# A change to a kernel

A Trainium2 kernel in raw Bass. Each change is traced through the code before it is run; then its result is given, and at the end why.

## The inputs

From the reference program:

~~~python
D_MODEL = 2048
BATCH = 1
SEQ = 512
DEPTH = 1
CTX_LEN = 256
GRID_W = 64
N_DIR = 2
D_MIX = D_MODEL
SSD_WIDTH = D_MIX // 2
GDN_WIDTH = D_MIX - SSD_WIDTH
SSD_HEAD_DIM = 64
SSD_HEADS = SSD_WIDTH // SSD_HEAD_DIM
SSD_GROUPS = 2
SSD_HEADS_PER_GROUP = SSD_HEADS // SSD_GROUPS
SSD_STATE = 128
SSD_CONV_DIM = SSD_WIDTH + 2 * SSD_GROUPS * SSD_STATE
GDN_HEAD_DIM = 128
GDN_HEADS = GDN_WIDTH // GDN_HEAD_DIM
GDN_CONV_DIM = 3 * GDN_WIDTH
CONV_K = 5
CHUNK = 128
EPS = 1e-6
OFF_XBC = D_MIX
OFF_DT = OFF_XBC + SSD_CONV_DIM
OFF_QKV = OFF_DT + N_DIR * SSD_HEADS
OFF_BETA = OFF_QKV + GDN_CONV_DIM
OFF_ALPHA = OFF_BETA + N_DIR * GDN_HEADS
IN_DIM = OFF_ALPHA + N_DIR * GDN_HEADS
DEPTH_2 = 2
PLE_DIM = 256
N_EVEN = (DEPTH_2 + 1) // 2
N_ODD = DEPTH_2 // 2
CHUNK_2 = 64
CONV_W = 4
A_DK = 128
A_WIDTH = D_MODEL // 2
A_HEADS = A_WIDTH // A_DK
A_DV = A_WIDTH // A_HEADS
A_QK = A_HEADS * A_DK
B_WIDTH = D_MODEL // 2
B_BLOCK = 128
B_BLOCKS = B_WIDTH // B_BLOCK
LRU_C = 8.0
def setup_inputs(seed=0):
    out = dict(first_inputs(seed))
    for name, value in second_inputs(seed + 1).items():
        if name != "x":
            out[name + "_2"] = value
    return out
def setup_inputs(seed=0):
    import zlib
    import numpy as np
    out = dict(_drawn_inputs(seed))
    spreads = {}
    factors = {'ctx': 3.457,
     'c_ctx': 4.806,
     'b_ada': 4.068,
     'post_norm_w': 3.183,
     'conv_ssd_b': 6.318,
     'ssd_d': 4.496,
     'ssd_norm_w': 3.596,
     'gdn_norm_w': 6.105,
     'e_norm_2': 4.794,
     'a_lb_logits_2': 8.0,
     'a_norm_2': 8.0,
     'b_conv_b_2': 3.45,
     'b_b_r_2': 8.0,
     'b_b_i_2': 5.551,
     'o_norm_2': 6.565,
     'c_conv_b_2': 200.0,
     'c_b_i_2': 64.0,
     'c_norm_2': 30.631,
     'ple_norm_2': 39.088,
     'final_norm_2': 20.534}
    for name, (base, spread) in spreads.items():
        noise = np.random.default_rng([zlib.crc32(name.encode()), seed]).standard_normal(out[name].shape)
        drawn = base * np.exp(spread * noise) if base else spread * noise
        out[name] = jnp.asarray(drawn.astype(out[name].dtype))
    for name, factor in factors.items():
        out[name] = (out[name] * factor).astype(out[name].dtype)
    return out
~~~

## The kernel

This version passes the check below. Parts that the changes do not touch are left out, as marked.

~~~python
from contextlib import ExitStack
import numpy as np
import concourse.bass as bass
from concourse import mybir
F32 = mybir.dt.float32
F32R = mybir.dt.float32r
ALU = mybir.AluOpType
ACT = mybir.ActivationFunctionType
AX = mybir.AxisListType
EXP_LN = "natural_log_exp_and_others"
P = 128
D = 2048
KD = D // P
# ... lines 14 to 23 left out
def stage(build):
    def run(nc, *args, **kwargs):
        before = nc.snapshot_sems()
# ... lines 27 to 77 left out
def gdn_stage(nc, consts, kq, kq_in, qkvT, tabs, cum_rows, gnorm, zT, yT, blocks_in, blocks_out, w_mix, y_ready, mix_part, kq_tile):
    ORDER = [list(range(CHUNKS)), [1, 0, 5, 4, 3, 2]]
    ident, ones, neg = consts["ident"], consts["ones"], consts["neg"]
    with ExitStack() as ctx:
        def sb(name, *shape):
            return ctx.enter_context(nc.sbuf_tensor("gdn_" + name, [P, *shape], F32))
        def sem(name):
            return nc.alloc_semaphore("gdn_" + name)
# ... lines 86 to 109 left out
        with ExitStack() as early:
            def split(part):
                return early.enter_context(nc.sbuf_tensor(f"mx_y_{part}", [P, MIX, LAT], F32R))
# ... lines 113 to 159 left out
        def _(sp):
            def load_kq(hd):
# ... lines 162 to 164 left out
                sp.dma_start(q_n[hd % 2][:], qkvT[hd, :, CTX:TOK]).then_inc(kq_in[hd % 2], 16)
                sp.dma_start(k_n[hd % 2][:], qkvT[hd + GDN_H]).then_inc(kq_in[hd % 2], 16)
# ... lines 167 to 505 left out
        def _(act):
# ... lines 507 to 509 left out
            def squares(hd):
                act.wait_ge(kq_in[hd % 2], 32 * (hd // 2 + 1))
# ... lines 512 to 715 left out
        def _(dve):
# ... lines 717 to 772 left out
            def steps(j, between):
                for n in range(CHUNKS):
                    for d in range(2):
# ... lines 776 to 795 left out
                        if n >= 4:
                            dve.wait_ge(o_ready, O_STEPS * j + 2 * (n - 2) + d + 1)
                            dve.wait_ge(o_set, O_STEPS * j + 4)
                            cols = slice((c - 2) * P, (c - 1) * P)
# ... lines 800 to 818 left out
            mix.split_low(dve, 1)
            split_y(range(2, MIX))
            mix.split_low(dve, mix.ring)
# ... lines 822 to 829 left out
            for j in range(PAIRS):
# ... lines 831 to 839 left out
                if not more:
                    tail.split_low(dve, len(tail.chunks))
# ... lines 842 to 854 left out
                if j == PAIRS - 2:
# ... lines 856 to 859 left out
                    tail.split_low(dve, 5)
                finish(j)
                if j == PAIRS - 2:
                    tail.split_low(dve, 6)
# ... lines 864 to 896 left out
def columns(cols, name, lo=0, n=None):
    for t, tile in enumerate(ROWS):
        at = 0
        for key, rows in tile:
            if key == name:
# ... lines 902 to 908 stand in the diff
    TILES = TOK // P
    RING, ROWS_IN = len(w), 4
    PIECES = KD // ROWS_IN
    GROUPS = [4, 0, 5, 1, 6, 2, 7, 3]
    SLOTS = 4
    x_ctx, x_lat = x
    regions = [(0, CTX, vec["gain_c"], vec["shift_c"]), (CTX, LAT, vec["gain_l"], vec["shift_l"])]
    with ExitStack() as ctx:
        def sb(name, *shape, dt=F32):
            return ctx.enter_context(nc.sbuf_tensor("mod_" + name, [P, *shape], dt))
        def sem(name):
            return nc.alloc_semaphore("mod_" + name)
        ident, ones = consts["ident"], consts["ones"]
        c_in, sel = sb("c_in", 2, KD), sb("sel", 2)
        eps = sb("eps", 1)
# ... lines 924 to 930 stand in the diff
        mod_p = ctx.enter_context(nc.psum_tensor("mod_p", [P, 2 * KD, 2], F32))
        cols_p = ctx.enter_context(nc.psum_tensor("mod_cols_p", [P, 4, P], F32))
        turned_rows = [mod_p[:, 0:GROUP, :], cols_p[:, 0, 0:2 * GROUP].rearrange("p (b t) -> p b t", t=2)]
        ident_in, others_in, rows_in, cleared = sem("ident_in"), sem("others_in"), sem("rows_in"), sem("cleared")
# ... lines 935 to 940 left out
        normed, hi_set, lo_set = sem("normed"), sem("hi_set"), sem("lo_set")
        gates_ready, rows_set, rows_turned = sem("gates_ready"), sem("rows_set"), sem("rows_turned")
        dve_n, act_n, vec_n = sem("dve_n"), sem("act_n"), sem("vec_n")
# ... lines 944 to 950 stand in the diff
        @block.sync
        def _(sp):
            sp.dma_start(ident[:], a["c_ident"]).then_inc(ident_in, 16)
            sp.dma_start(c_in[:, 0, :], a["c"].rearrange("b (p k) -> (b p) k", k=KD)).then_inc(c_loaded, 16)
            sp.dma_start(c_in[:, 1, :], a["c_ctx"].rearrange("(p k) -> p k", k=KD)).then_inc(c_loaded, 16)
            for m, g in enumerate(GROUPS):
# ... lines 957 to 970 left out
            for n in range(lead.RING):
                sp.wait_ge(piece_done, len(GROUPS) * PIECES - RING + 1 + n // 2)
# ... lines 973 to 976 left out
        def _(pe):
# ... lines 978 to 989 left out
            def product(m, between=lambda j: None):
# ... lines 991 to 994 left out
                for j in range(PIECES):
                    n = m * PIECES + j
                    pe.wait_ge(w_in[n % RING], 16 * (n // RING + 1))
                    for kk in range(ROWS_IN):
                        last = pe.matmul(acc[m % 2][kk * B32:(kk + 1) * B32, :], c_pad[:, j * ROWS_IN + kk, :], w[n % RING][:, kk, :],
# ... lines 1000 to 1002 left out
            def row_out(m):
# ... lines 1004 to 1010 left out
                for b in range(GROUP):
                    last = pe.matmul(turned_rows[m % 2][:, b, :], mod_row[:, b * P:(b + 1) * P], sel[:], start=True, stop=True)
                last.then_inc(row_turned, 1)
            def gates(ks):
                for k in ks:
                    pe.wait_ge(lo_set, k + 1)
                    for r, (t0_, n, _, _) in enumerate(regions):
                        out, (hi, lo) = gate_sums[r][0:GATES, 0:n], u[r]
                        pe.matmul(out, small_hi[:, k, :], hi[:, k, :], start=(k == 0), stop=False)
                        pe.matmul(out, small_hi[:, k, :], lo[:, k, :], start=False, stop=False)
                        last = pe.matmul(out, small_lo[:, k, :], hi[:, k, :], start=False, stop=(k == KD - 1))
                return last
            def project(ks):
                for k in ks:
                    c, kk = k // 4, k % 4
                    pe.wait_ge(lead.lo_set, lead.RING + c + 1)
                    pe.wait_ge(lo_set, k + 1)
                    if k == 0:
# ... lines 1029 to 1039 stand in the diff
                turn(i)
            product(0)
            turn(TILES - 2)
            row_out(0)
# ... lines 1044 to 1059 left out
            def between(gate_ks, project_ks):
                def step(j):
                    if gate_ks[j]:
                        gates(gate_ks[j])
                    project(project_ks[j])
# ... lines 1065 to 1068 left out
            row_out(4)
            product(5, between([(4, 5), (6, 7), (), ()], [(), (), (3,), ()]))
            row_out(5)
            product(6, between([()] * 4, [(4, 5), (6,), (7,), ()]))
# ... lines 1073 to 1079 stand in the diff
            last.then_inc(rows_turned, 1)
        @block.scalar
        def _(act):
            def square(i):
# ... lines 1084 to 1093 left out
            def high(ks):
                for k in ks:
                    act.wait_ge(vec_set, 2 * (k // GROUP) + 2)
                    act.wait_ge(normed, k + 1)
                    for (at, n, _, shift), (hi, _) in zip(regions, u):
                        ins = act.activation(hi[:, k, :], ring[:, k % SLOTS, at:at + n], ACT.Identity, bias=shift[:, k:k + 1])
# ... lines 1100 to 1136 left out
            high(range(0, GROUP))
            lead.split_high_early(act)
            row(3)
            high(range(GROUP, 2 * GROUP))
            row(4)
            row(5)
# ... lines 1143 to 1151 stand in the diff
            act.wait_ge(rows_turned, 1)
            act.activation(flat(raw[:]), gates_turned[:, 0:CHUNKS * GATES], ACT.Copy)
        @block.gpsimd
        def _(pool):
# ... lines 1156 to 1169 left out
        def _(dve):
# ... lines 1171 to 1205 left out
            def columns_of(m):
                g = GROUPS[m]
                blocks = slice(g * GROUP, (g + 1) * GROUP)
# ... lines 1209 to 1212 left out
                else:
                    here = slice(blocks.start - KD, blocks.stop - KD)
                    vec_link(dve.tensor_tensor(mod[:, blocks, :], turned_rows[m % 2], b_ada[:, blocks].unsqueeze(2)
                                               .to_broadcast([P, GROUP, 2]), ALU.add))
# ... lines 1217 to 1220 left out
            def first(ks):
                for k in ks:
                    if k >= SLOTS:
                        dve.wait_ge(lo_set, k - SLOTS + 1)
                    for (at, n, gain, _), part in zip(regions, x):
                        ins = dve.scalar_tensor_tensor(ring[:, k % SLOTS, at:at + n], part[:, k, :], gain[:, k:k + 1], x_inv[:, at:at + n],
                                                       ALU.mult, ALU.mult)
                    ins.then_inc(normed, 1)
            def low(ks):
                for k in ks:
                    dve.wait_ge(hi_set, k + 1)
                    for (at, n, _, shift), (hi, lo) in zip(regions, u):
                        ins = dve.scalar_tensor_tensor(lo[:, k, :], ring[:, k % SLOTS, at:at + n], shift[:, k:k + 1],
                                                       hi[:, k, :].bitcast(F32), ALU.add, ALU.subtract)
# ... lines 1235 to 1260 left out
            first(range(0, GROUP))
            low(range(0, 1))
            columns_of(2)
            low(range(1, GROUP))
            first(range(GROUP, 2 * GROUP))
# ... lines 1266 to 1276 stand in the diff
        self.consts, self.cols, self.c_act, self.post_gain = consts, cols, c_act, post_gain
        self.w_v = a["w_ada"].rearrange("l (p k) n -> (l p) k n", k=KD)
        self.groups = D // self.WIDE
        self.pieces = self.groups * KD // self.ROWS
        self.w = w
        self.acc = ctx.enter_context(nc.sbuf_tensor("gate_acc", [P, self.groups, self.WIDE], F32))
        self.w_in = [nc.alloc_semaphore(f"gate_w_in{i}") for i in range(2)]
        self.summed, self.ready, self.biased = (nc.alloc_semaphore("gate_" + n) for n in ("summed", "ready", "biased"))
# ... lines 1285 to 1315 left out
        last.then_inc(self.ready, 1)
    def finish(self, dve, bank):
        dve.wait_ge(self.ready, 1)
        dve.tensor_tensor(self.post_gain, bank[:, 0:KD], columns(self.cols, "b_ada")[:, 2 * KD:3 * KD], ALU.add).then_inc(self.biased, 1)
# ... lines 1320 to 1326 stand in the diff
        self.order = list(range(self.EARLY, self.EARLY + self.RING))
        self.w_in = [nc.alloc_semaphore(f"first_w_in{r}") for r in range(self.RING)]
        self.hi_set, self.lo_set = nc.alloc_semaphore("first_w_hi_set"), nc.alloc_semaphore("first_w_lo_set")
        self.done = nc.alloc_semaphore("first_chunk_done")
    def load_early(self, sp):
        for c in range(self.EARLY):
            sp.dma_start(self.early_w[c][:], self.chunk(c)).then_inc(self.w_in[c], 16)
    def split_high_early(self, act):
        for c in range(self.EARLY):
            act.wait_ge(self.w_in[c], 16)
            act.activation(self.early_hi[c][:], self.early_w[c][:], ACT.Copy).then_inc(self.hi_set, 1)
    def split_low_early(self, dve):
        dve.sem_inc(self.lo_set, self.RING)
        for c in range(self.EARLY):
            dve.wait_ge(self.hi_set, c + 1)
            dve.tensor_tensor(self.early_lo[c][:], self.early_w[c][:], self.early_hi[c][:].bitcast(F32), ALU.subtract
                              ).then_inc(self.lo_set, 1)
# ... lines 1344 to 1351 stand in the diff
    def split_low(self, dve, ns):
        for j in self.order[ns]:
            r = j % self.RING
            dve.wait_ge(self.hi_set, j + 1)
            dve.tensor_tensor(self.tiles[2][r][:], self.tiles[0][r][:], self.tiles[1][r][:].bitcast(F32), ALU.subtract
                              ).then_inc(self.lo_set, 1)
class ZLead:
    RING = 4
    def __init__(self, nc, owner, w):
        self.source = w.rearrange("(k p) n -> p k n", p=P)
        self.chunks = list(range(self.RING))
        self.w, self.w_hi, self.w_lo = ([owner.enter_context(nc.sbuf_tensor(f"z_{nm}{r}", [P, Projection.CHUNK], dt, side="right"))
                                         for r in self.chunks] for nm, dt in (("w", F32), ("w_hi", F32R), ("w_lo", F32R)))
        self.w_in = [nc.alloc_semaphore(f"z_w_in{r}") for r in self.chunks]
        self.hi_set, self.lo_set = nc.alloc_semaphore("z_hi_set"), nc.alloc_semaphore("z_lo_set")
# ... lines 1367 to 1369 left out
    def split_high(self, act):
        for r in self.chunks:
            act.wait_ge(self.w_in[r], 16)
            act.activation(self.w_hi[r][:], self.w[r][:], ACT.Copy).then_inc(self.hi_set, 1)
    def split_low(self, dve):
        for r in self.chunks:
            dve.wait_ge(self.hi_set, r + 1)
            dve.tensor_tensor(self.w_lo[r][:], self.w[r][:], self.w_hi[r][:].bitcast(F32), ALU.subtract).then_inc(self.lo_set, 1)
# ... lines 1378 to 1386 left out
def project_stage(nc, name, x, segments, lat0=0, kd=KD, x_from=None, reload=None, context=None, gate=None, lead=None, kept=None,
                  conv_tiles=None, following=None):
    has_ctx = lat0 > 0
    has_conv = any(s.kind in ("conv5", "conv4") for s in segments)
    C = min(4, kd)
    KC = kd // C
    R = C
# ... lines 1394 to 1397 left out
    with ExitStack() as ctx:
        def sb(nm, *shape, dt=F32):
            return ctx.enter_context(nc.sbuf_tensor(f"{name}_{nm}", [P, *shape], dt))
        def sem(nm):
            return nc.alloc_semaphore(f"{name}_{nm}")
        tokens = lat0 + LAT
        w, w_hi, w_lo = lead.tiles
        early = lead.lows
        out_b = [sb(f"out{b}", 2 if any(s.kind == "sig2" for s in segments) else 1, tokens) for b in range(2)]
        raw, mixed = conv_tiles
        banks = 2 if has_ctx or any(s.kind == "tok" for s in segments) else 1
        acc = [[[ctx.enter_context(nc.psum_tensor(f"{name}_acc{q}{i}{r}", [P, 512], F32)) for r in range(q == 0, banks)]
                for i in range(2)] for q in range(2)]
# ... lines 1411 to 1420 left out
        for g in segments:
            chunk0 = blocks_done // 2 * C
            plan.append(dict(
                hi=Sig(hi_s, 2 * C, chunk0), lo=Sig(lo_s, 2 * C, chunk0 + R), done=Sig(done_s, 2 * C, chunk0),
# ... lines 1425 to 1440 left out
        all_rounds = sum(g.rounds for g in segments)
        def gate_pieces(g, it):
            passed = sum(h.rounds for h in segments[:segments.index(g)]) + it + 1
            return -(-gate.pieces * passed // (all_rounds - 1))
        def rounds(eng, body):
            for g, pl in zip(segments, plan):
                last = g is segments[-1]
# ... lines 1448 to 1457 left out
        def _(sp):
            def body(g, pl, it, final):
                w_v = g.w.rearrange("(k p) n -> p k n", p=P)
                for j in range(2 * C):
                    q, c = j // C, j % C
                    if g is not segments[0] or it > 0 or j > lead.order[-1]:
# ... lines 1464 to 1466 left out
                    if gate is not None and j == C:
                        if g is segments[0] and it == 0:
# ... lines 1469 to 1472 left out
            following.load(sp)
        @block.tensor
        def _(pe):
# ... lines 1476 to 1482 stand in the diff
                    pe.wait_ge(lo_s, pl["lo"].value(it, j + 1))
                    if final and q == 1 and c == C - 1:
                        pe.wait_ge(evac_s, plan[-1]["evac"].value(segments[-1].rounds - 1, 2))
                        gate.columns_of(pe, acc[0][0][1])
                    if x_from is not None and g is segments[0] and q == 0:
                        pe.wait_ge(x_lo_set, c + 1)
                    hi, lo = w_hi[j % R], w_lo[j % R]
                    for kk in range(KC):
                        k = c * KC + kk
                        first, end = k == 0, k == kd - 1
                        if g.kind == "tok":
                            for m in range(LAT // P):
                                out = acc[q][m // 2][m % 2][:, 0:PAIR]
                                here = slice(lat0 + m * P, lat0 + (m + 1) * P)
                                pe.matmul(out, x_hi[:, k, here], hi[:, kk, :], start=first, stop=False)
                                pe.matmul(out, x_hi[:, k, here], lo[:, kk, :], start=False, stop=False)
                                last = pe.matmul(out, x_lo[:, k, here], hi[:, kk, :], start=False, stop=end)
                            continue
                        for i in range(2):
                            wh, wl = hi[:, kk, i * P:(i + 1) * P], lo[:, kk, i * P:(i + 1) * P]
                            lat = acc[q][i][0][:, :]
                            pe.matmul(lat, wh, x_hi[:, k, :], start=first, stop=False)
                            pe.matmul(lat, wh, x_lo[:, k, :], start=False, stop=False)
                            if g.context[q]:
                                context = acc[q][i][1][:, 0:lat0]
                                pe.matmul(context, wh, c_hi[:, k, :], start=first, stop=False)
                                pe.matmul(context, wh, c_lo[:, k, :], start=False, stop=False)
                                pe.matmul(context, wl, c_hi[:, k, :], start=False, stop=end)
                            last = pe.matmul(lat, wl, x_hi[:, k, :], start=False, stop=end)
# ... lines 1512 to 1514 left out
        def _(act):
# ... lines 1516 to 1536 left out
            def body(g, pl, it, final):
                for q in range(2):
                    for c in range(C if not (final and q == 1) else 0):
                        j = (q + 1) * C + c
                        r = j % R
                        if g is segments[0] and it == 0 and j <= lead.order[-1]:
# ... lines 1543 to 1546 left out
                    if final and q == 1:
                        following.split_high(act)
                    act.wait_ge(done_s, pl["done"].value(it, (q + 1) * C))
                    if g is segments[0] and it == 0 and q == 0:
# ... lines 1551 to 1587 left out
        def _(dve):
# ... lines 1589 to 1591 left out
            if any(g.kind == "gate" for g in segments):
                dve.sem_inc(out_s, 2)
            lead.split_low(dve, slice(early, lead.RING))
            def taps(g, pl, it, s):
# ... lines 1596 to 1606 left out
                for j in (0, 1, 3, 4) if g.kind == "conv5" else (0, 1, 2):
                    off = j - main
                    dve.wait_ge(tap_s, pl["taps"].value(it, n))
                    if g.kind == "conv5":
                        if context:
                            out = slice(max(0, -off), lat0 - max(0, off))
                            src = slice(max(0, off), lat0 - max(0, -off))
# ... lines 1614 to 1616 left out
                        out = slice(max(0, -off), GRID_W - max(0, off))
                        src = slice(max(0, off), GRID_W - max(0, -off))
# ... lines 1619 to 1627 left out
            def body(g, pl, it, final):
                for q in range(2):
                    for c in range(C if not (final and q == 1) else 0):
                        j = (q + 1) * C + c
                        r = j % R
                        if g is segments[0] and it == 0 and j <= lead.order[-1]:
                            continue
                        dve.wait_ge(hi_s, pl["hi"].value(it, j + 1))
                        dve.tensor_tensor(w_lo[r][:], w[r][:], w_hi[r][:].bitcast(F32), ALU.subtract).then_inc(lo_s, 1)
                    if final and q == 1:
                        following.split_low(dve)
# ... lines 1639 to 1680 left out
        self.acc, self.rows_set = acc, rows_set
# ... lines 1682 to 1686 left out
class Lead:
    SLOTS = 6
    def __init__(self, nc, name, chunks):
        self.chunks = chunks
        self.first, self.rest = range(len(chunks) - 1), range(len(chunks) - 1, len(chunks))
        self.w_in = [nc.alloc_semaphore(f"{name}_w_in{r}") for r in range(self.SLOTS)]
        self.hi_set, self.lo_set = nc.alloc_semaphore(f"{name}_hi_set"), nc.alloc_semaphore(f"{name}_lo_set")
    def place(self, slots, total):
        ring = len(slots[0])
        last = sorted((total - 1 - (total - 1 - r) % ring, r) for r in range(self.SLOTS))
# ... lines 1697 to 1703 left out
    def split_high(self, act, chunk_done, chunks):
        for j in chunks:
            act.wait_ge(self.w_in[j], 16)
            act.wait_ge(chunk_done, self.last_use[j] + 1)
            act.activation(self.w_hi[j][:], self.w[j][:], ACT.Copy).then_inc(self.hi_set, 1)
    def split_low(self, dve, chunks):
        for j in chunks:
            dve.wait_ge(self.hi_set, j + 1)
            dve.tensor_tensor(self.w_lo[j][:], self.w[j][:], self.w_hi[j][:].bitcast(F32), ALU.subtract).then_inc(self.lo_set, 1)
class Projection:
    CHUNK = 4 * P
    def __init__(self, nc, ctx, name, x, jobs, ring, inv, inv_col=None, acc=None, abreast=(), slots=None, lead=None, ahead=None):
        self.ahead = ahead or 2 * ring
        self.x_hi, self.x_lo = x
        self.jobs, self.ring, self.inv, self.inv_col = jobs, ring, inv, inv_col
        def sem(nm):
            return nc.alloc_semaphore(f"{name}_{nm}")
# ... lines 1721 to 1726 left out
        self.acc = acc or [[ctx.enter_context(nc.psum_tensor(f"{name}_acc{q}{i}", [P, 512], F32)) for i in range(2)] for q in range(2)]
# ... lines 1728 to 1738 left out
        self.order, n = [], 0
# ... lines 1740 to 1756 left out
        else:
            self.w_in, self.hi_set, self.lo_set = [sem(f"w_in{r}") for r in range(ring)], sem("hi_set"), sem("lo_set")
# ... lines 1759 to 1789 left out
    def load_weights(self, sp, upto):
        while self.loads < min(upto, len(self.chunks)):
            m = self.loads
            job, k0, rows = self.chunks[m]
            if m >= self.ring:
                sp.wait_ge(self.lo_set, m - self.ring + 1)
            k0 = k0 if job.k_rows is None else job.k_rows[k0 // rows]
            src = job.w.rearrange("(k p) n -> p k n", p=P)[:, k0:k0 + rows, job.col:job.col + job.width]
            sp.dma_start(self.w[m % self.ring][:].rearrange("p (k n) -> p k n", k=rows), src
                         ).then_inc(self.w_in[m % self.ring], 16)
# ... lines 1800 to 1826 left out
    def pe_steps(self, pe, count):
        for _ in range(count):
# ... lines 1829 to 1845 left out
            hi, lo = self.w_hi[m % self.ring][:, here], self.w_lo[m % self.ring][:, here]
# ... lines 1847 to 1874 left out
    def split_high(self, act, upto):
        while self.his < min(upto, len(self.chunks)):
            m = self.his
            act.wait_ge(self.w_in[m % self.ring], 16 * (m // self.ring + 1))
            if m >= self.ring:
                act.wait_ge(self.chunk_done, m - self.ring + 1)
            act.activation(self.w_hi[m % self.ring][:], self.w[m % self.ring][:], ACT.Copy).then_inc(self.hi_set, 1)
            self.his += 1
    def split_low(self, eng, upto):
        while self.los < min(upto, len(self.chunks)):
            m = self.los
            eng.wait_ge(self.hi_set, m + 1)
            eng.tensor_tensor(self.w_lo[m % self.ring][:], self.w[m % self.ring][:], self.w_hi[m % self.ring][:].bitcast(F32),
                              ALU.subtract).then_inc(self.lo_set, 1)
            self.los += 1
# ... lines 1890 to 1915 left out
        acc = self.accumulator(n)
# ... lines 1917 to 1957 left out
class GateColumns:
    def __init__(self, nc, ctx, a, raw, gdn_tabs, ssd_tabs, cum_rows, consts, cum_bank, total_bank):
# ... lines 1960 to 1964 left out
        def sem(name):
            return nc.alloc_semaphore("fg_" + name)
# ... lines 1967 to 2058 left out
        order, self.before = [], {}
# ... lines 2060 to 2088 left out
def ssd_stage(nc, a, consts, u, w_z, raw, cum_split, gdn_tabs, tabs, cum_rows, xbcT, norm_w, zT, yT, kq_tile, kq, kq_in, qkvT, made, lead):
    ORDER = [list(range(CHUNKS)), [1, 0, 5, 4, 3, 2]]
    EXPO_BANK = [0, 1, 5, 6]
    RING = 4
    ident, ones, neg = consts["ident"], consts["ones"], consts["neg"]
    with ExitStack() as ctx:
        def sb(name, *shape):
            return ctx.enter_context(nc.sbuf_tensor("ssd_" + name, [P, *shape], F32))
        def sem(name):
            return nc.alloc_semaphore("ssd_" + name)
# ... lines 2099 to 2141 left out
        def _(sp):
# ... lines 2143 to 2156 left out
            def load_kq(hd):
                sp.dma_start(kq[hd][:, 0:LAT], qkvT[hd, :, CTX:TOK]).then_inc(kq_in[hd], 16)
                sp.dma_start(kq[hd][:, LAT:LAT + TOK], qkvT[hd + GDN_H]).then_inc(kq_in[hd], 16)
# ... lines 2160 to 2465 left out
class InputSplit:
    def __init__(self, nc, name, ones, h, sum_sq, gain, proj, inv, eps, bank, made):
        self.ones, self.h, self.sum_sq, self.gain, self.proj, self.inv, self.eps, self.bank = ones, h, sum_sq, gain, proj, inv, eps, bank
        self.made = made
        def sem(nm):
            return nc.alloc_semaphore(f"{name}_{nm}")
# ... lines 2472 to 2503 left out
class MixedInput:
    def __init__(self, nc, name, ones, h, h_dram, mix_part, y_dram, post_gain, gain, proj, lead, y_ring, mixed, sq, total, inv, eps, bank,
                 u_set):
        self.ones, self.h, self.h_dram, self.y_dram, self.post_gain, self.gain = ones, h, h_dram, y_dram, post_gain, gain
        self.proj, self.lead, self.y_ring, self.mixed, self.sq, self.total = proj, lead, y_ring, mixed, sq, total
# ... lines 2509 to 2511 left out
        def sem(nm):
            return nc.alloc_semaphore(f"{name}_{nm}")
# ... lines 2514 to 2643 left out
class EvenSlots:
    PER_HEAD = 10
# ... lines 2646 to 2650 left out
        self.order = [("mix", n) for n in range(self.LEAD)] + [("f", 0), ("q", 0), ("v", 0), ("f", 1)]
# ... lines 2652 to 2686 left out
def even_stage(nc, a, consts, cols, vec, h, h_dram, mix_part, y_first, y_dram, slots, following, p_tok, p_in, u, make_tail):
# ... lines 2688 to 2694 left out
    with ExitStack() as ctx:
        def sb(name, *shape, dt=F32):
            return ctx.enter_context(nc.sbuf_tensor("ev_" + name, [P, *shape], dt))
        def sem(name):
            return nc.alloc_semaphore("ev_" + name)
# ... lines 2700 to 2754 left out
        tiles = [sn[b][:, i, :] for b in range(2) for i in range(2)] + [v_tok[b][:, LAT * i:LAT * (i + 1)] for b in range(2) for i in range(2)]
# ... lines 2756 to 3155 left out
def odd_stage(nc, a, consts, cols, h, qk_dram, v_dram, y_dram, sum_sq, lead, following, p_tok, p_in, u, make_tail):
# ... lines 3157 to 3162 left out
    GATE_JOB, EARLY, PER_HEAD = 2, 21, 4
    FIRST_LOAD, FIRST_MADE = 18, (0, 9, 17)
    ADD_BANK = (3, 0, 1)
    with ExitStack() as ctx:
        def sb(name, *shape, dt=F32, owner=ctx):
            return owner.enter_context(nc.sbuf_tensor("od_" + name, [P, *shape], dt))
        def sem(name):
            return nc.alloc_semaphore("od_" + name)
# ... lines 3171 to 3203 left out
        def rows8(name, *shape):
            return early.enter_context(nc.sbuf_tensor("od_" + name, [ML_H, *shape], F32))
        gate_rows = sb("gate_rows", LAT, owner=early)
# ... lines 3207 to 3232 left out
        def _(sp):
# ... lines 3234 to 3242 left out
            for n in range(EARLY):
# ... lines 3244 to 3248 left out
                if n == GATE_JOB:
                    sp.wait_ge(proj.evacuated, n + 1)
                    for i in range(2):
                        sp.dma_start(raw_gates[:, i, :], gate_rows[112 + 8 * i:120 + 8 * i, :]).then_inc(gate_moved, 16)
# ... lines 3253 to 3276 left out
        def _(pe):
# ... lines 3278 to 3295 left out
            for hd in range(ML_H):
                proj.pe_steps(pe, KD)
                if hd == 0:
                    pe.wait_ge(tabs_set, 1)
                    pe.wait_ge(inv_col_set, 1)
                    pe.wait_ge(proj.evacuated, EARLY)
# ... lines 3302 to 3406 left out
        def _(pool):
            for hd in range(ML_H):
# ... lines 3409 to 3412 left out
                pool.wait_ge(proj.finished, proj.finish_no[EARLY + PER_HEAD * hd + 3])
# ... lines 3414 to 3508 left out
class Tail:
    RING, STATS_LAG, EARLY, FIRST_X = 6, 7, 2, 6
    NEXT_MADE = 8
    def __init__(self, nc, owner, a, consts, cols, h, i, w_out, y_dram, sum_sq, lead, p_tok, p_in, u, u_space, h_dram=None, out=None,
                 following=None, next_gain=None):
        self.next_gain = next_gain
        self.i, self.h, self.y_dram, self.sum_sq, self.lead, self.p_tok, self.p_in = i, h, y_dram, sum_sq, lead, p_tok, p_in
# ... lines 3516 to 3528 left out
        def sb(name, *shape, dt=F32):
            return owner.enter_context(nc.sbuf_tensor(f"ta{i}_{name}", [P, *shape], dt))
        def sem(name):
            return nc.alloc_semaphore(f"ta{i}_{name}")
# ... lines 3533 to 3540 left out
        self.acc = [banks[2:4], banks[0:2]]
# ... lines 3542 to 3639 left out
    def tensor(self, pe, second_free=None, third_free=None):
        acc, jobs, RING = self.acc, self.jobs, self.RING
        pe.wait_ge(self.p_set, 2)
        for n, job in enumerate(jobs):
# ... lines 3644 to 3650 left out
            for k in range(job.kd):
# ... lines 3652 to 3660 left out
                for b in range(job.width // P):
                    at = k % rows * job.width + b * P
                    hi, lo = self.w_hi[m % RING][:, at:at + P], self.w_lo[m % RING][:, at:at + P]
# ... lines 3664 to 3686 left out
    def scalar(self, act, late_free=None):
        RING, acc, h, inv, inv_col, embed = self.RING, self.acc, self.h, self.inv, self.inv_col, self.embed
        first_chunk, chunk_done, following = self.first_chunk, self.chunk_done, self.following
        done = [RING]
        def split_high(upto):
            while done[0] < min(upto, len(self.chunk_job)):
                m = done[0]
                act.wait_ge(self.w_in[m % RING], 16 * (m // RING + 1))
                if m >= RING:
                    act.wait_ge(chunk_done, m - RING + 1)
                act.activation(self.w_hi[m % RING][:], self.w[m % RING][:], ACT.Copy).then_inc(self.hi_set, 1)
                done[0] += 1
        def gate_high(lo, hi):
            for k in range(lo, hi):
                act.wait_ge(self.out_added, k + 1)
                act.activation((self.p_hi if k < self.EARLY else self.x_hi)[:, k, :], h[:, k, :], ACT.Copy).then_inc(self.h_hi_set, 1)
# ... lines 3703 to 3710 left out
        for n in range(self.FIRST_OUT, len(self.jobs)):
# ... lines 3712 to 3724 left out
            if n == self.MADE_AT:
                act.wait_ge(chunk_done, first_chunk[self.FIRST_OUT])
                gate_high(0, self.EARLY)
            if n == self.FIRST_GATE - 1:
                gate_high(self.FIRST_X, KD)
            if following is not None and n == len(self.jobs) - 1:
                following.split_high(act, chunk_done, range(2))
                for c in range(3):
                    following.split_high(act, chunk_done, range(c + 2, c + 3))
# ... lines 3734 to 3790 left out
    def vector(self, dve, late_free=None):
        RING, acc, h, inv, inv_col, embed = self.RING, self.acc, self.h, self.inv, self.inv_col, self.embed
        first_chunk, chunk_done, following = self.first_chunk, self.chunk_done, self.following
        done = [RING]
        def split_low(upto):
            while done[0] < min(upto, len(self.chunk_job)):
                m = done[0]
                dve.wait_ge(self.hi_set, m + 1)
                dve.tensor_tensor(self.w_lo[m % RING][:], self.w[m % RING][:], self.w_hi[m % RING][:].bitcast(F32), ALU.subtract
                                  ).then_inc(self.lo_set, 1)
                done[0] += 1
        def gate_low(lo, hi):
            for k in range(lo, hi):
                hi_x, lo_x = (self.p_hi, self.p_lo) if k < self.EARLY else (self.x_hi, self.x_lo)
                dve.wait_ge(self.h_hi_set, k + 1)
                dve.tensor_tensor(lo_x[:, k, :], h[:, k, :], hi_x[:, k, :].bitcast(F32), ALU.subtract).then_inc(self.h_set, 1)
        for n in range(2, self.FIRST_OUT):
# ... lines 3808 to 3810 left out
            split_low(n + RING - 1)
        dve.memset(self.eps[:], EPS).then_inc(self.eps_set, 1)
        for n in range(self.FIRST_OUT, len(self.jobs)):
            job = self.jobs[n]
            if n == self.FIRST_GATE - 1:
                split_low(first_chunk[self.FIRST_GATE] + RING - 1)
                gate_low(self.EARLY, self.FIRST_X)
            split_low(first_chunk[n + 1] + RING)
# ... lines 3819 to 3823 left out
            if n == self.MADE_AT:
                gate_low(0, self.EARLY)
# ... lines 3826 to 3833 left out
            if following is not None and n == len(self.jobs) - 1:
                following.split_low(dve, range(2))
                for c in range(3):
                    following.split_low(dve, range(c + 2, c + 3))
# ... lines 3838 to 3859 left out
def kernel_program(nc, a, out):
# ... lines 3861 to 3865 left out
    held = nc.snapshot_sems()
    with ExitStack() as ctx:
# ... lines 3868 to 3877 left out
        def split_pair(owner, name, *shape):
            return [owner.enter_context(nc.sbuf_tensor(f"{name}_{part}", [P, *shape], F32R)) for part in ("hi", "lo")]
# ... lines 3880 to 3883 left out
        def overlay(name, *shape):
            return laid.enter_context(nc.sbuf_tensor(name, [P, *shape], F32))
        with ExitStack() as first:
# ... lines 3887 to 3892 left out
            with ExitStack() as laid:
                cum_split = [laid.enter_context(nc.sbuf_tensor("ssd_cum_split", [P, SSD_G, P], F32R)),
                             laid.enter_context(nc.sbuf_tensor("ssd_pick", [P, LC, 2, HPG], F32R))]
            with ExitStack() as gates:
                z_space = first.enter_context(ExitStack())
                raw_gates = gates.enter_context(nc.sbuf_tensor("raw_gates", [P, CHUNKS, GATES], F32))
                with ExitStack() as inner:
                    def half(owner, name, part, n):
                        return owner.enter_context(nc.sbuf_tensor(f"{name}_{part}", [P, KD, n], F32R))
                    with nc.sbuf_tensor("x1", [P, KD, LAT], F32, side="right") as x_lat, \
                            nc.sbuf_tensor("x1_inv", [P, TOK], F32, side="right") as x_inv:
# ... lines 3904 to 3906 left out
                        def early(part, dt):
                            return [laid.enter_context(nc.sbuf_tensor(f"p1_{part}{c}", [P, 4, 2 * P], dt)) for c in range(first_w.EARLY)]
                        with ExitStack() as laid:
                            overlay("pad_early_hi", 3 * KD // 4 * LAT)
                            first_w.early_hi = early("early_hi", F32R)
                        u_hi = half(gates, "u1", "hi", LAT)
                        with ExitStack() as laid:
                            overlay("pad_early_lo", KD // 2 * LAT)
                            first_w.early_w, first_w.early_lo = early("early_w", F32), early("early_lo", F32R)
# ... lines 3916 to 3924 left out
                        ctx_hi = half(inner, "u1_ctx", "hi", CTX)
# ... lines 3926 to 3933 left out
                        with ExitStack() as laid:
                            first_w.tiles = [[laid.enter_context(nc.sbuf_tensor(f"p1_{nm}{r}", [P, 4, 2 * P], dt)) for r in range(4)]
                                             for nm, dt in (("w", F32), ("w_hi", F32R), ("w_lo", F32R))]
                        first_w.tiles = [part[2:] + part[:2] for part in first_w.tiles]
                        with ExitStack() as laid:
                            wide01 = [laid.enter_context(nc.psum_tensor(f"mod_wide{i}", [P, 4, P], F32)) for i in range(2)]
# ... lines 3940 to 3945 stand in the diff
                    with ExitStack() as laid:
                        conv_tiles = [[laid.enter_context(nc.sbuf_tensor(f"p1_{nm}{b}", [P, TOK], F32, side="right")) for b in range(2)]
                                      for nm in ("raw", "mixed")]
                    kq_tile = first.enter_context(nc.sbuf_tensor("kq", [P, CHUNKS * GW], F32, side="right"))
                    kq = [kq_tile[:, n * (LAT + TOK):min((n + 1) * (LAT + TOK), CHUNKS * GW)] for n in range(3)]
                    kq_in = [nc.alloc_semaphore(f"kq_in{i}") for i in range(2)]
# ... lines 3952 to 3958 stand in the diff
                    made = project_stage(nc, "p1", u, [
                        Segment(w_in, OFF_QKV, GDN_H, "conv5", qkv, ACT.Silu, gdn_taps, None, QKV_BLOCKS, (False, False)),
                        Segment(w_in, OFF_QKV + GDN_H * P, 2 * GDN_H, "conv5", qkv[GDN_H:], ACT.Silu, gdn_taps[:, GDN_H:], None,
                                QKV_BLOCKS),
# ... lines 3963 to 3967 left out
                ssd_stage(nc, a, consts, u, w_in, raw_gates, cum_split, gdn_tabs, ssd_tabs, cum_rows, xbc, columns(cols, "ssd_norm_w"), z1, y1[0:8],
                          kq_tile, kq, kq_in, qkv, made, z_lead)
                z_space.close()
                nc.clear_and_free_semaphores(nc.allocated_since(joined))
                nc.all_engine_barrier()
            mix_part = scratch("mix_part", KD, P, LAT)
            gdn_stage(nc, consts, kq, kq_in, qkv, gdn_tabs, cum_rows, columns(cols, "gdn_norm_w"), z1[8:16], y1[8:16],
# ... lines 3975 to 3979 left out
        p_tok, p_in = sb("p_tok", LAT // P, 2 * P), nc.alloc_semaphore("p_in")
        slots = [[ctx.enter_context(nc.sbuf_tensor(f"{nm}{r}", [P, Projection.CHUNK], dt)) for r in range(6)]
                 for nm, dt in (("w", F32), ("w_hi", F32R), ("w_lo", F32R))]
        def embed_lead(i):
            return Lead(nc, f"lead{i}", [(a["ple_w_2"][i], 0, 2, 2 * P * n, 2 * P) for n in range(Lead.SLOTS)])
        leads = [embed_lead(0)]
        odd_lead = Lead(nc, "odd_lead", [(o_in, n % 4 * 4, 4, P * (n // 4), P) for n in range(Lead.SLOTS - 1)])
# ... lines 3987 to 3992 left out
        def first_tail(owner):
            owner.enter_context(nc.sbuf_tensor("sum_sq_pad", [P, LAT], F32))
# ... lines 3995 to 4027 left out
~~~

## The check

Each version is built for the chip and then run in the instruction-level simulator with its race detector on. The run must end, and the outputs must be finite and agree with the reference within bounds. A version can fail by a data race, a semaphore race, a deadlock, NaN or inf, wrong values, a read of memory that it has not written, or a refusal by the build. The simulator fills memory that was never written with NaN and refuses most reads of bytes that still belong to an earlier tile.

## Change 1, to the kernel above

~~~diff
--- before.py
+++ after.py
@@ -902,7 +902,6 @@
                 return cols[:, t, at + lo:at + (rows if n is None else lo + n)]
             at += rows
     raise KeyError(name)
-@stage
 def opening_stage(nc, a, consts, cols, vec, x, x_inv, c_act, c_pad, u, tok, rows, sq, sum_sq, w_small, w_parts, h_dram, kept, raw, w, lead, wide01):
     GROUP = 4
     WIDE = GROUP * P
@@ -924,7 +923,7 @@
         t0, t1, t2 = sb("t0", 8), sb("t1", 8), sb("t2", 8)
         mod_row, mod = sb("mod_row", WIDE), sb("mod", 2 * KD, 2)
         ring = sb("ring", SLOTS, TOK)
-        gate_rows = ring[:, (KD - GROUP) % SLOTS, :]
+        gate_rows = ring[:, SLOTS - 1, :]
         small_hi, small_lo = sb("small_hi", KD, GATES, dt=F32R), sb("small_lo", KD, GATES, dt=F32R)
         wide = wide01 + [ctx.enter_context(nc.psum_tensor(f"mod_wide{i}", [P, 4, P], F32)) for i in range(2, 4)]
         acc = [ctx.enter_context(nc.psum_tensor(f"mod_acc{i}", [P, WIDE], F32)) for i in range(2)]
@@ -944,7 +943,7 @@
         w_v = a["w_ada"].rearrange("l (p k) n -> (l p) k n", k=KD)
         n_rows = sum(len(t) for t in ROWS)
         gate_sums = [wide[2][:].rearrange("p k t -> p (k t)"), wide[3][:].rearrange("p k t -> p (k t)")]
-        gates_turned = acc[0]
+        gates_turned = acc[1]
         def x_part(i):
             return (x_ctx, i * P) if i < CTX_CHUNKS else (x_lat, (i - CTX_CHUNKS) * P)
         block = ctx.enter_context(nc.Block())
@@ -1029,11 +1028,12 @@
                         pe.wait_ge(ln_set, 2)
                     hi, lo = u[1]
                     for i in range(2):
-                        wh, wl = (t[c][:, kk, i * P:(i + 1) * P] for t in (lead.early_hi, lead.early_lo))
+                        tiles = (lead.early_hi, lead.early_lo) if c < lead.EARLY else lead.tiles[1:]
+                        wh, wl = (t[c][:, kk, i * P:(i + 1) * P] for t in tiles)
                         out = lead.acc[i][:, :]
                         pe.matmul(out, wh, hi[:, k, :], start=(k == 0), stop=False)
                         pe.matmul(out, wh, lo[:, k, :], start=False, stop=False)
-                        last = pe.matmul(out, wl, hi[:, k, :], start=False, stop=False)
+                        last = pe.matmul(out, wl, hi[:, k, :], start=False, stop=(k == KD - 1))
                     if kk == 3:
                         last.then_inc(lead.done, 1)
             for i in range(TILES - 2):
@@ -1073,7 +1073,9 @@
             row_out(6)
             product(7, between([(8, 9), (10,), (11,), ()], [()] * 4))
             row_out(7)
+            project(range(2 * GROUP, 3 * GROUP))
             gates(range(3 * GROUP, KD)).then_inc(gates_ready, 1)
+            project(range(3 * GROUP, KD))
             pe.wait_ge(rows_set, len(regions))
             for m in range(CHUNKS):
                 last = pe.transpose(gates_turned[:, m * GATES:(m + 1) * GATES], gate_rows[0:GATES, m * P:(m + 1) * P], ident[0:GATES, 0:GATES])
@@ -1143,9 +1145,10 @@
             high(range(2 * GROUP, 3 * GROUP))
             row(6)
             row(7)
+            lead.split_high(act, slice(0, 1))
             act.wait_ge(lead.done, lead.EARLY)
             high(range(3 * GROUP, KD))
-            lead.split_high(act)
+            lead.split_high(act, slice(1, lead.RING))
             act.wait_ge(gates_ready, 1)
             for r, (at, n, _, _) in enumerate(regions):
                 act.activation(gate_rows[0:GATES, at:at + n], gate_sums[r][0:GATES, 0:n], ACT.Copy).then_inc(rows_set, 1)
@@ -1266,11 +1269,13 @@
             lead.split_low_early(dve)
             for g in range(1, len(GROUPS) // 2):
                 columns_of(2 * g + 1)
+                if g == len(GROUPS) // 2 - 1:
+                    lead.split_low(dve, slice(0, 1))
                 low(range(GROUP * g, GROUP * (g + 1)))
                 if g + 1 < len(GROUPS) // 2:
                     columns_of(2 * g + 2)
                     first(range(GROUP * (g + 1), GROUP * (g + 2)))
-            lead.split_low(dve, slice(0, lead.lows))
+            lead.split_low(dve, slice(1, lead.lows))
 class GateStream:
     ROWS, WIDE = 4, 512
     def __init__(self, nc, ctx, a, consts, cols, c_act, post_gain, w):
@@ -1320,7 +1325,7 @@
         dve.wait_ge(self.biased, 1)
         dve.tensor_tensor(self.post_gain, self.post_gain, columns(self.cols, "post_norm_w"), ALU.mult)
 class FirstWeights:
-    EARLY, RING = 2, 4
+    EARLY, RING, MADE = 2, 4, 4
     def __init__(self, nc, chunk, lows):
         self.chunk, self.lows, self.tiles = chunk, lows, None
         self.early_w = self.early_hi = self.early_lo = self.acc = None
@@ -1344,8 +1349,8 @@
     def load(self, sp, n):
         r = self.order[n] % self.RING
         sp.dma_start(self.tiles[0][r][:], self.chunk(self.order[n])).then_inc(self.w_in[r], 16)
-    def split_high(self, act):
-        for j in self.order:
+    def split_high(self, act, ns):
+        for j in self.order[ns]:
             r = j % self.RING
             act.wait_ge(self.w_in[r], 16 * (j // self.RING + 1))
             act.activation(self.tiles[1][r][:], self.tiles[0][r][:], ACT.Copy).then_inc(self.hi_set, 1)
@@ -1476,7 +1481,7 @@
             def body(g, pl, it, final):
                 for j in range(2 * C):
                     q, c = j // C, j % C
-                    if g is segments[0] and it == 0 and j < lead.EARLY:
+                    if g is segments[0] and it == 0 and j < lead.MADE:
                         continue
                     if c == 0:
                         pe.wait_ge(evac_s, pl["evac"].value(it, 2 * q - 2))
@@ -3940,6 +3945,7 @@
                         first_w.acc = [inner.enter_context(nc.psum_tensor(f"p1_acc0{i}0", [P, 512], F32)) for i in range(2)]
                         laid_w = inner.enter_context(nc.sbuf_tensor("p1_space", [P, 5 * 16 * P], F32))
                         kept = nc.alloc_semaphore("x_kept")
+                        joined = nc.snapshot_sems()
                         opening_stage(nc, a, consts, cols, vec, (x_ctx, x_lat), x_inv, c_act, c_pad, (u_ctx, u), tok, rows, sq, sum_sq, w_small,
                                       [w_in[:, OFF_DT:OFF_QKV], w_in[:, OFF_BETA:OFF_BETA + 4 * GDN_H]], h_dram, kept, raw_gates, pieces, first_w, wide01)
                     inner.enter_context(nc.sbuf_tensor("p1_space_lo", [P, 8 * 2 * P], F32))
@@ -3952,7 +3958,6 @@
                     with ExitStack() as laid:
                         gate_w = [laid.enter_context(nc.sbuf_tensor(f"gate_w{b}", [P, GateStream.ROWS, GateStream.WIDE], F32, side="right"))
                                   for b in range(2)]
-                    joined = nc.snapshot_sems()
                     z_lead = ZLead(nc, z_space, w_in)
                     gdn_taps, ssd_taps = columns(cols, "conv_gdn_w"), columns(cols, "conv_ssd_w")
                     ssd_bias = columns(cols, "conv_ssd_b")
~~~

### Trace

1. Inventory, in diff order.
   - `@stage` is dropped from `opening_stage`, so its closing work goes too.
   - `gate_rows` moves from ring slot (16-4)%4 = 0 to slot 3.
   - `gates_turned` moves from PSUM `acc[0]` to `acc[1]`.
   - `project` on the PE picks early tiles for c < 2, else `lead.tiles[1:]`; `stop` is set at k = 15.
   - The PE gains `project(8..11)` and `project(12..15)` around the last `gates`.
   - ACT converts the first ring chunk before `high(12..15)`, the other three after.
   - DVE makes the first low part after `columns_of(7)`, the rest at the end.
   - `MADE = 4` replaces `EARLY` in the PE skip of `project_stage`.
   - `joined` is taken before `opening_stage`.

2. Chunk numbers. `self.order = list(range(2, 6))` = [2,3,4,5], slots j%4 = 2,3,0,1. `slice(0,1)` is chunk 2 in slot 2, and `slice(1, RING)` is chunks 3,4,5. For c = 2 and 3 the PE reads `t[c]` of `tiles[1]` and `tiles[2]`, slots 2 and 3. These hold rows 8..11 and 12..15 of the same weight block. The operands match in meaning and dtype (F32R both).

3. Is `lead.lows` large enough for chunk 3? Its constructor call is left out. If it were 1, `slice(1,1)` would be empty and the PE would wait for ever on chunk 3. The space decides: `p1_space` is 5*16*128*4 = 40960 bytes, ten tiles of 4096. Four `w` and four `w_hi` take eight, leaving two `w_lo`; `p1_space_lo` adds 8192 bytes after the stage, two more. The rotation `part[2:] + part[:2]` puts slots 2 and 3 on the first two. So exactly two lows, chunks 2 and 3, exist during the opening. `slice(1,2)` makes chunk 3.

4. Semaphore values. `split_low_early` adds 4, then 1 twice: `lead.lo_set` = 6. Chunk 2 gives 7, chunk 3 gives 8. The PE waits for RING+c+1 = 5, 6, 7, 8, which matches. `hi_set` is 2 after the early pair; chunk 2 gives 3, and DVE waits for j+1 = 3, then 4. `w_in[2]` and `w_in[3]` are awaited at 16, first loads of those slots; chunks 4 and 5 await 32 on slots 0 and 1, after the early loads. Every wait has its increment.

5. Can the new order deadlock? PE: product(7), row_out(7), project(8..11), gates(12..15), project(12..15). ACT: row(7), high of chunk 2, wait `lead.done` >= 2, high(12..15), high of chunks 3..5. DVE: columns_of(7), low of chunk 2, low(12..15), low of chunk 3. project(8..11) needs u lows 9..12, made at g = 2, and value 7, made after columns_of(7), whose row the PE issued beforehand. `lead.done` = 2 comes from k = 7 in product(6). gates(12..15) then needs u lows 13..16, which wait only for ACT. project(12..15) needs value 8, after low(12..15) and ACT's chunk 3. ACT's wait for `gates_ready` comes after all four conversions. No cycle appears.

6. Do early writes strike ada pieces still being read? Chunk 2's `w_hi` and `w_lo` lie in `p1_space`, shared with the piece ring. Formerly ACT's conversion followed high(12..15), which waits for vec_set 8 and thus product 7. Now it follows `row(7)`, which must read product 7's sums; its wait is left out, but the accumulator read cannot precede that product. The Trainium skill's TensorE page has matmuls complete in program order, so all 32 pieces are then read. DVE's low follows columns_of(7), which consumes row 7's turned output.

7. Early overlays. `early_hi` lies behind a pad of 12 u blocks, so u_hi blocks 12..15 cover its 8 KiB. `act.wait_ge(lead.done, lead.EARLY)` still guards those writes; later increments 3 and 4 only raise the count. `early_lo` is under u_lo 12..15, and low(12) waits for u `hi_set` 13, behind that same wait. The new projects do not read early tiles.

8. `gate_rows` in slot 3. Slot 3 last holds k = 15, read by high(15) and low(15). ACT writes the rows after `gates_ready`, whose matmul waited for u low 16. Both readers are finished. The PE transposes wait for rows_set 2.

9. `gates_turned` in `acc[1]`. Product(7) wrote this bank and `row(7)` read it on ACT, which sets rows_set later. The PE writes only after rows_set 2. 6*64 = 384 columns fit one 512-word bank. ACT's final read waits for rows_turned.

10. Accumulation into `lead.acc`. k = 0 carries `start`; k = 1..15 do not; the last product has `stop`. These banks are separate from `gate_sums`, so the PSUM page's warning about two groups in one bank does not bite. The first segment has context (False, False), so no context product is lost by skipping chunks 2 and 3.

11. Handover. `MADE` = 4 skips j = 0..3. `lead.done` is 4, just what ACT awaits before evacuating q = 0. j = 4 is c = 0 of q = 1 and keeps its evacuation wait. DVE continues with `slice(2, 4)`, chunks 4 and 5, whose `w_hi` were made in the opening. Nothing is computed twice.

12. Removal of `@stage`. The wrapper's body is left out; it takes a semaphore snapshot. The opening's semaphores now survive until `nc.allocated_since(joined)` is cleared after the ssd stage. `kept` is allocated above the snapshot and stays outside, as before. Name prefixes differ, and the semaphore total cannot be formed.

13. Is memory reuse across the boundary ordered? If the end of `nc.Block()` joins the engines, yes. If not, consider the handover pieces: DVE's lows 4 and 5 go to `p1_space_lo`, the first 8 KiB of the old `mod_` area. Ring slot 0 lies there and slot 3 lies beyond 9 KiB, so `gate_rows` is clear; slots 0 and 1 were read by ACT before hi_set 5. PSUM `acc[0]` would serve q = 1 while `acc[1]` is a context bank the first segment leaves unused. The remaining place is the gate weight load on the sync queue: `gate_w` may lie over `x_lat` and `x_inv`, which DVE reads in first(12..15), and the sync engine can leave at piece_done 29. The wait before that load is left out. `kept` alone would cover a store, not the DVE read. This stays open unless the block end joins. The explicit clear after `ssd_stage`, with its barrier only behind it, suggests that the block end already joins engines, since the clear itself must follow their waits.

14. Weighing. Counts, tiles, flags and order inside the opening all agree. The riskiest new access is the early write of chunk 2's high and low tiles over the ada pieces, closed by `row(7)` and `columns_of(7)`. The remaining doubt is a race at the removed stage end, which depends on unseen joining. The forecast is a pass, with a data race as the alternative.

Verdict before the run: it passes the check (chance of passing: 70 in 100).

### Result

The version deadlocked.

~~~text
DeadlockException: Deadlock detected!
simulate(): machine quiescent with 39 timeline(s) still parked — deadlock:
  core 0 I-11174: parked on SemWait { wait: SyncWait { sync_type: semaphore, id: 148, ant_name: Some("kq_in0"), wait_mode: sem_ge_imm, wait_value: Some(32), wait_reg: None }, receive_overhead_ns: 8 }
  core 0 I-11929: parked on SemWait { wait: SyncWait { sync_type: semaphore, id: 156, ant_name: Some("gdn_normed"), wait_mode: sem_ge_imm, wait_value: Some(2), wait_reg: None }, receive_overhead_ns: 8 }
  core 0 I-12016: parked on SemWait { wait: SyncWait { sync_type: semaphore, id: 155, ant_name: Some("gdn_inv_norm"), wait_mode: sem_ge_imm, wait_value: Some(2), wait_reg: None }, receive_overhead_ns: 11 }
  core 0 I-8629: parked on SemWait { wait: SyncWait { sync_type: semaphore, id: 169, ant_name: Some("gdn_a_turned_set"), wait_mode: sem_ge_imm, wait_value: Some(1), wait_reg: None }, receive_overhead_ns: 0 }
[cut]
~~~

## Trying a fix

The message parks a wait on `kq_in0` for 32, the value in `squares(0)`: `act.wait_ge(kq_in[hd % 2], 32 * (hd // 2 + 1))`. The waits shown on `gdn_normed` and `gdn_inv_norm` for 2 likely follow from it; the list is cut. Head 0's two loads, 16 + 16, are issued by `load_kq` in `ssd_stage`. The change moved `joined = nc.snapshot_sems()` above `opening_stage`, thus also above the allocation of `kq_in`. After `ssd_stage`, `nc.allocated_since(joined)` includes both `kq_in` semaphores, and the clear wipes the 32 that `gdn_stage` needs. The repair must keep both outside that set. Allocating them before the snapshot does so and still frees the opening's semaphores; moving the snapshot back would not free them there. No other allocation is printed between the two snapshot places outside `opening_stage`, and `kept` already precedes both.

~~~diff
--- before.py
+++ after.py
@@ -3946,4 +3946,5 @@
                         laid_w = inner.enter_context(nc.sbuf_tensor("p1_space", [P, 5 * 16 * P], F32))
                         kept = nc.alloc_semaphore("x_kept")
+                        kq_in = [nc.alloc_semaphore(f"kq_in{i}") for i in range(2)]
                         joined = nc.snapshot_sems()
                         opening_stage(nc, a, consts, cols, vec, (x_ctx, x_lat), x_inv, c_act, c_pad, (u_ctx, u), tok, rows, sq, sum_sq, w_small,
@@ -3955,5 +3956,4 @@
                     kq_tile = first.enter_context(nc.sbuf_tensor("kq", [P, CHUNKS * GW], F32, side="right"))
                     kq = [kq_tile[:, n * (LAT + TOK):min((n + 1) * (LAT + TOK), CHUNKS * GW)] for n in range(3)]
-                    kq_in = [nc.alloc_semaphore(f"kq_in{i}") for i in range(2)]
                     with ExitStack() as laid:
                         gate_w = [laid.enter_context(nc.sbuf_tensor(f"gate_w{b}", [P, GateStream.ROWS, GateStream.WIDE], F32, side="right"))
~~~

Both `kq_in` semaphores stay allocated with their counts through the clear, so head 0 finds 32 in `gdn_stage`. The peak number of semaphores before the clear does not rise; two more stay held after it, as in the kernel that passed, while the opening's are freed. Only the place of allocation changes. What remains is a second fault hidden behind the deadlock, such as wrong values from the new chunk order or a later race; the trace's counts make that unlikely. Chance of passing: 90 in 100.

The patched version passed the check.

The run confirms that keeping `kq_in` out of the cleared set ends the deadlock, and the whole check passes (not run on a chip). The patch cures the fault: the counts now survive, with no wait added and no part of the change given up. The two hunks are one move and were tested together. That `ssd_stage` issues head 0's loads rests on left-out call lines, though both runs agree with it.

## Why change 1 failed

The rule comes from the code: a semaphore whose count a later stage awaits must not be in the set that `nc.clear_and_free_semaphores(nc.allocated_since(joined))` clears. Before the change `joined` was taken after the `kq_in` allocation, which kept the pair out. A chip would be harmed too (not run): the clear is part of the program, and the Trainium skill's page on debugging hangs names unsatisfiable semaphore waits as a cause.

The trace in hindsight. Step 12 went wrong. It noted that everything since `joined` is cleared after the ssd stage, then checked only `kept`: "`kept` is allocated above the snapshot and stays outside, as before." The allocation of `kq_in` was printed between the new and old places of `joined`, and `kq_in` is an argument of both `ssd_stage` and `gdn_stage`. The increments in `load_kq(hd)` and the wait in `squares(hd)` were printed too.

Step 13 read the same clear only as evidence that a block end joins engines, without asking which live counts it erases. That inference remains unproved by the printed code. Its open doubt, a race on the `gate_w` load, was not reported. The patched version keeps the removal of `@stage` and passed the race detector; that settles nothing about a chip.

Step 14 repeats the omission: it calls a race at the removed stage end "the remaining doubt" and does not weigh the clear.

Steps 4 and 5 hold for the opening's own waits, but they do not look at counts that must outlive the clear.

To carry over. When a semaphore snapshot that bounds a later clear is moved, list every allocation between its old and new places, and check for each whether it is still used after the clear. A later wait may need increments made before the clear, and the call also frees the semaphore.
